# A change to a kernel

A Trainium2 kernel in Tile. Each change is traced through the code before it is run; then its result is given, and at the end why.

## The inputs

From the reference program:

~~~python
D_MODEL = 2048
BATCH = 1
SEQ = 256
DEPTH = 2
GRID_W = 64
CTX_LEN = 256
D_MIX = D_MODEL
SGU_WIDTH = D_MIX // 2
SGU_GROUPS = 8
SGU_GROUP_DIM = SGU_WIDTH // SGU_GROUPS
CHUNK = 128
ATTN_WIDTH = D_MIX - SGU_WIDTH
HEAD_DIM = 128
N_Q_HEADS = ATTN_WIDTH // HEAD_DIM
N_KV_HEADS = 2
KV_WIDTH = N_KV_HEADS * HEAD_DIM
Q_BLOCK = 128
ROPE_THETA = 10000.0
EPS = 1e-6
SPLIT_POINTS = (
    SGU_WIDTH,
    2 * SGU_WIDTH,
    3 * SGU_WIDTH,
    3 * SGU_WIDTH + ATTN_WIDTH,
    3 * SGU_WIDTH + ATTN_WIDTH + KV_WIDTH,
    3 * SGU_WIDTH + ATTN_WIDTH + 2 * KV_WIDTH,
)
KV_START = SPLIT_POINTS[3]
KV_END = SPLIT_POINTS[5]
D_IN = SPLIT_POINTS[5] + ATTN_WIDTH
kernel_name = "hybrid_sgu_gqa_prefix_dit_block"
_drawn_inputs = setup_inputs
def setup_inputs(seed: int = 0) -> dict:
    key = jax.random.key(seed)
    ks = jax.random.split(key, 16)
    f32 = jnp.float32
    nrm = lambda k, shape: jax.random.normal(k, shape, f32)
    return {
        "x": nrm(ks[0], (BATCH, SEQ, D_MODEL)),
        "c": nrm(ks[1], (BATCH, D_MODEL)),
        "ctx": nrm(ks[2], (BATCH, CTX_LEN, D_MODEL)),
        "c_ctx": nrm(ks[3], (D_MODEL,)),
        "norm_w": 1.0 + 0.02 * nrm(ks[4], (DEPTH, D_MODEL)),
        "w_mod": 0.5 * D_MODEL ** -0.5 * nrm(ks[5], (DEPTH, D_MODEL, 3 * D_MODEL)),
        "b_mod": 0.01 * nrm(ks[6], (DEPTH, 3 * D_MODEL)),
        "w_in": D_MODEL ** -0.5 * nrm(ks[7], (DEPTH, D_MODEL, D_IN)),
        "w_sgu": CHUNK ** -0.5 * nrm(ks[8], (DEPTH, SGU_GROUPS, CHUNK, CHUNK)),
        "b_sgu": 1.0 + 0.02 * nrm(ks[9], (DEPTH, SGU_GROUPS, CHUNK)),
        "v_norm_w": 1.0 + 0.02 * nrm(ks[10], (DEPTH, SGU_GROUPS, SGU_GROUP_DIM)),
        "q_norm_w": 1.0 + 0.02 * nrm(ks[11], (DEPTH, HEAD_DIM)),
        "k_norm_w": 1.0 + 0.02 * nrm(ks[12], (DEPTH, HEAD_DIM)),
        "w_out": D_MIX ** -0.5 * nrm(ks[13], (DEPTH, D_MIX, D_MODEL)),
    }
def setup_inputs(seed=0):
    import zlib
    import numpy as np
    out = dict(_drawn_inputs(seed))
    spreads = {}
    factors = {'ctx': 5.516,
     'norm_w': 8.0,
     'b_mod': 6.729,
     'b_sgu': 8.0,
     'v_norm_w': 8.0,
     'q_norm_w': 8.0,
     'k_norm_w': 8.0}
    for name, (base, spread) in spreads.items():
        noise = np.random.default_rng([zlib.crc32(name.encode()), seed]).standard_normal(out[name].shape)
        drawn = base * np.exp(spread * noise) if base else spread * noise
        out[name] = __import__('jax').numpy.asarray(drawn.astype(out[name].dtype))
    for name, factor in factors.items():
        out[name] = (out[name] * factor).astype(out[name].dtype)
    return out
~~~

## The kernel

This version passes the check below.

~~~python
from contextlib import ExitStack
import concourse.bass as bass
import concourse.tile as tile
from concourse import mybir
from concourse._compat import with_exitstack
F32 = mybir.dt.float32
F32R = mybir.dt.float32r
AF = mybir.ActivationFunctionType
ALU = mybir.AluOpType
AX = mybir.AxisListType
PSUM = bass.MemoryType.PSUM
P = 128
D = 2048
KT = D // P
SEQ = 256
CTX = 256
NTOK = SEQ + CTX
D_IN = 5632
EPS = 1e-6
HD = 128
NLAT = SEQ // P
NT = NTOK // P
PE_MODS = 9
NHELD = 3
WAVE = [{2: (0,), 5: (1,), 8: (2,), 11: (3,), 12: (4,)}, {0: (0,), 3: (1,), 5: (2,), 7: (3,), 9: (4,)},
        {0: (0,), 2: (1,), 4: (2,), 6: (3,), 7: (4,)}]
LAT = (0, 1)
CTXT = (2, 3)
@with_exitstack
def mixer_kernel(ctx: ExitStack, tc: tile.TileContext, a, out):
    nc = tc.nc
    V, S, G, T = nc.vector, nc.scalar, nc.gpsimd, nc.tensor
    cp = ctx.enter_context(tc.tile_pool(name="const", bufs=1))
    u8 = ctx.enter_context(tc.tile_pool(name="u8", bufs=13))
    rawp = ctx.enter_context(tc.tile_pool(name="rawp", bufs=3))
    hlp = ctx.enter_context(tc.tile_pool(name="hlp", bufs=3))
    sp = ctx.enter_context(tc.tile_pool(name="small", bufs=2))
    accp = ctx.enter_context(tc.tile_pool(name="accp", bufs=4, space=PSUM))
    modp = ctx.enter_context(tc.tile_pool(name="modp", bufs=1, space=PSUM))
    msp = ctx.enter_context(tc.tile_pool(name="msp", bufs=3, space=PSUM))
    ctx.enter_context(tc.manual_schedule(engines={mybir.EngineType.PE}))
    cnt = [0]
    def nm(s):
        cnt[0] += 1
        return f"{s}_{cnt[0]}"
    def big(shape, dt=F32, s="big"):
        return u8.tile(shape, dt, tag="u8", name=nm(s))
    def ptile(shape, dt, s="pt"):
        return u8.tile(shape, dt, tag="pt", name=nm(s), bufs=2)
    def misc(s="ms"):
        return msp.tile([P, 512], F32, tag="ms", name=nm(s))
    def const(shape, s, dt=F32):
        return cp.tile(shape, dt, tag=s, name=nm(s))
    def small(shape, tag, dt=F32, bufs=None):
        kw = {} if bufs is None else {"bufs": bufs}
        return sp.tile(shape, dt, tag=tag, name=nm(tag), **kw)
    def t2(shape, s, dt=F32):
        return sp.tile(shape, dt, tag="t2", name=nm(s), bufs=8)
    def view(ap, pat, **kw):
        return ap.rearrange(pat, **kw)
    cc = const([P, KT, 2], "cc")
    nc.sync.dma_start(out=cc, in_=a["cc"])
    xT = []
    for g in range(4):
        t_ = big([P, 4, NTOK], s="xT")
        nc.sync.dma_start(out=t_, in_=view(a["xT"][4 * g * P:(4 * g + 4) * P], "(k p) t -> p k t", p=P))
        xT.append(t_)
    ident = const([P, P], "ident")
    G.dma_start(out=ident, in_=a["ident"])
    sel = const([P, 2], "sel")
    G.dma_start(out=sel, in_=a["sel"])
    ones = const([P, P], "ones")
    V.memset(ones, 1.0)
    nhalf = const([P, 16], "nhalf")
    V.memset(nhalf, -0.5)
    sc = const([P, KT, 32], "sc")
    V.memset(sc, 0.0)
    S.activation(sc[:, :, 0:2], cc, AF.Silu)
    def load_bc(dst, row):
        nc.sync.dma_start(out=dst, in_=row.partition_broadcast(P))
    def layer_consts(l):
        L = {"l": l}
        bm = const([P, 3 * KT], f"bm{l}")
        nc.sync.dma_start(out=bm, in_=a["bmt"][l])
        nw = const([P, KT], f"nw{l}")
        nc.sync.dma_start(out=nw, in_=a["nwt"][l])
        b1 = const([P, KT], f"b1{l}")
        V.tensor_scalar(out=b1, in0=bm[:, KT:2 * KT], scalar1=1.0, scalar2=None, op0=ALU.add)
        L["bm"], L["nw"], L["b1"] = bm, nw, b1
        for key in "ABG":
            L[key] = const([P, KT, 2], f"mod{key}{l}")
        return L
    def layer_consts2(l, L):
        vn = const([P, 8], "vn")
        nc.sync.dma_start(out=vn, in_=a["vnt"][l])
        L["vn"] = vn
        cs = t2([P, 2, 2, HD], "cs")
        nc.sync.dma_start(out=cs, in_=a["cossin"])
        for key, wname, scl in (("k", "k_norm_w", None), ("q", "q_norm_w", HD ** -0.5)):
            w = const([P, HD], "w" + key)
            load_bc(w, a[wname][l])
            if scl is not None:
                V.tensor_scalar(out=w, in0=w, scalar1=scl, scalar2=None, op0=ALU.mult)
            C = const([P, NLAT, HD], "C" + key)
            Sn = const([P, NLAT, HD], "S" + key)
            wb = view(w, "p (o d) -> p o d", o=1).broadcast_to([P, NLAT, HD])
            V.tensor_tensor(out=C, in0=cs[:, 0], in1=wb, op=ALU.mult)
            ws4 = view(w, "p (x h d) -> p x h d", x=2, h=2)
            for h in range(2):
                for n in range(NLAT):
                    V.tensor_tensor(
                        out=view(Sn[:, n], "p (x h d) -> p x h d", x=2, h=2)[:, :, h],
                        in0=view(cs[:, 1, n], "p (x h d) -> p x h d", x=2, h=2)[:, :, h],
                        in1=ws4[:, :, 1 - h], op=ALU.mult)
            L["w" + key], L["C" + key], L["S" + key] = w, C, Sn
    def raw_piece(W, col0, g):
        r = rawp.tile([P, 4, 512], F32, tag="raw", name=nm("raw"))
        nc.sync.dma_start(
            out=r, in_=view(W[4 * g * P:(4 * g + 4) * P, col0:col0 + 512], "(k p) n -> p k n", p=P))
        return r
    def split_piece(rs):
        n = rs.shape[1]
        hi = hlp.tile([P, 2, 512], F32R, tag="hi", name=nm("hi"))[:, :n]
        lo = hlp.tile([P, 2, 512], F32R, tag="lo", name=nm("lo"))[:, :n]
        S.copy(hi, rs)
        V.tensor_tensor(out=lo, in0=rs, in1=hi.bitcast(F32), op=ALU.subtract)
        return hi, lo
    def split_pieces(r):
        return [split_piece(r[:, 2 * s:2 * s + 2, :]) for s in range(2)]
    OFF = {"shift": 0, "scale": D, "gate": 2 * D}
    def mod_items(L, parts, on_pe, streams=(0, 1)):
        st = {}
        nb = sum(n for _, _, n in parts)
        wd = nb * P
        def load(g):
            def f():
                r = rawp.tile([P, 4, 512], F32, tag="raw", name=nm("raw"))
                o = 0
                for kind, kt, n in parts:
                    c0 = OFF[kind] + kt * P
                    nc.sync.dma_start(
                        out=r[:, :, o:o + n * P],
                        in_=view(a["w_mod"][L["l"], 4 * g * P:(4 * g + 4) * P, c0:c0 + n * P],
                                 "(k p) n -> p k n", p=P))
                    o += n * P
                st[g] = r
            return f
        def compute(g):
            def f():
                r = st[g]
                if g == 0:
                    if on_pe:
                        st["ps"] = modp.tile([P, 512], F32, tag="mod", name=nm("mod"))
                    else:
                        st["acc"] = {s: t2([P, 512], "macc") for s in streams}
                for j in range(4):
                    kt = 4 * g + j
                    if on_pe:
                        T.matmul(st["ps"][32 * j:32 * j + 32, :wd], sc[:, kt, :], r[:, j, :wd],
                                 start=(g == 0), stop=(g == 3))
                        continue
                    for s in streams:
                        acc = st["acc"][s]
                        if kt == 0:
                            V.tensor_scalar(out=acc, in0=r[:, j, :], scalar1=sc[:, kt, s:s + 1], scalar2=None,
                                            op0=ALU.mult)
                        else:
                            V.scalar_tensor_tensor(out=acc, in0=r[:, j, :], scalar=sc[:, kt, s:s + 1], in1=acc,
                                                   op0=ALU.mult, op1=ALU.add)
                if g == 3 and on_pe:
                    st["part"] = t2([P, 512], "part")[:, :wd]
                    V.tensor_copy(st["part"], st["ps"][:, :wd])
            return f
        def finish():
            p2 = view(misc("ab")[:, 0:8], "p (j c) -> p j c", c=2)
            for j in range(nb):
                js = slice(j * P, (j + 1) * P)
                if on_pe:
                    T.matmul(p2[:, j, :], st["part"][:, js], sel, start=True, stop=True)
                else:
                    for s in streams:
                        T.matmul(p2[:, j, s:s + 1], st["acc"][s][:, js], ones[:, 0:1], start=True, stop=True)
            s0, s1 = streams[0], streams[-1] + 1
            o = 0
            for kind, kt, n in parts:
                src = p2[:, o:o + n, s0:s1]
                o += n
                ks = slice(kt, kt + n)
                def bc(t_, off=0):
                    return view(t_[:, off + kt:off + kt + n], "p (j o) -> p j o", o=1).broadcast_to([P, n, s1 - s0])
                if kind == "shift":
                    V.tensor_tensor(out=L["B"][:, ks, s0:s1], in0=src, in1=bc(L["bm"]), op=ALU.add)
                elif kind == "scale":
                    A_ = L["A"][:, ks, s0:s1]
                    V.tensor_tensor(out=A_, in0=src, in1=bc(L["b1"]), op=ALU.add)
                    V.tensor_tensor(out=A_, in0=A_, in1=bc(L["nw"]), op=ALU.mult)
                else:
                    V.tensor_tensor(out=L["G"][:, ks, s0:s1], in0=src, in1=bc(L["bm"], 2 * KT), op=ALU.add)
        return [load(g) for g in range(4)], [compute(g) for g in range(4)], finish
    def ab_items(L, kt, n, on_pe):
        return mod_items(L, [("shift", kt, n), ("scale", kt, n)], on_pe)
    def gate_items(L, kt, on_pe, streams=(0, 1)):
        return mod_items(L, [("gate", kt, 4)], on_pe, streams)
    tasks = []
    def spawn(gen, wait=0):
        tasks.append([gen, wait])
    def tick():
        for t in list(tasks):
            if t[1] > 0:
                t[1] -= 1
                continue
            try:
                t[1] = (next(t[0]) or 1) - 1
            except StopIteration:
                tasks.remove(t)
    def drain_task(gen):
        for _ in gen:
            pass
    def mod_task(items, k):
        prev = None
        for ld, cmp_, fin in items:
            for g in range(4):
                ld[g]()
                yield k - 2
                if prev:
                    prev[0]()
                    yield 2
                    if prev[1]:
                        prev[1]()
                else:
                    yield 2
                prev = (cmp_[g], fin if g == 3 else None)
        prev[0]()
        yield 2
        prev[1]()
    def three(ps, lh, rh, first, last):
        (lhi, llo), (rhi, rlo) = lh, rh
        T.matmul(ps, lhi, rhi, start=first, stop=False)
        T.matmul(ps, lhi, rlo, start=False, stop=False)
        T.matmul(ps, llo, rhi, start=False, stop=last)
    class Job:
        def __init__(self, W, col0, kind, n, operand, evac, order=(0, 1, 2, 3), pre=None, post=None):
            self.W, self.col0, self.kind, self.n = W, col0, kind, n
            self.operand, self.evac, self.order = operand, evac, order
            self.pre, self.post = pre, post
            self.ps = {}
        def units(self, i, pc):
            kt0 = 4 * self.order[i // 2] + 2 * (i % 2)
            first, last = i == 0, i == 7
            if self.kind == "tok":
                for tt in self.n:
                    if first:
                        self.ps[tt] = accp.tile([P, 512], F32, tag="acc", name=nm("acc"))
                    for k in range(2):
                        three(self.ps[tt], self.operand(kt0 + k, tt), (pc[0][:, k, :], pc[1][:, k, :]),
                              first and k == 0, last and k == 1)
                    if last:
                        self.evac(tt, self.ps[tt])
                    yield
                return
            for fb in range(4):
                if first:
                    self.ps[fb] = accp.tile([P, 512], F32, tag="acc", name=nm("acc"))
                ps = self.ps[fb][:, :self.n]
                fs = slice(fb * P, (fb + 1) * P)
                for k in range(2):
                    three(ps, (pc[0][:, k, fs], pc[1][:, k, fs]), self.operand(kt0 + k),
                          first and k == 0, last and k == 1)
                if last:
                    self.evac(fb, ps)
                if self.n == NTOK or fb % 2:
                    yield
    LOOK = 2
    class Stream:
        def __init__(self, jobs):
            self.jobs = jobs
            self.seq = [(j, i) for j in jobs for i in range(8)]
            self.raw, self.pcs, self.nr, self.ns = {}, {}, 0, 0
        def ahead(self, n):
            while self.ns < min(n + LOOK + 1, len(self.seq)):
                while self.nr < min(self.ns + 4, len(self.seq)):
                    j, i = self.seq[self.nr]
                    if i % 2 == 0:
                        self.raw[self.nr // 2] = raw_piece(j.W, j.col0, j.order[i // 2])
                    self.nr += 1
                r = self.raw[self.ns // 2]
                h = self.ns % 2
                self.pcs[self.ns] = split_piece(r[:, 2 * h:2 * h + 2, :])
                self.ns += 1
        def run(self, first, last):
            for n in range(first, last):
                self.ahead(n)
                j, i = self.seq[n]
                if i == 0 and j.pre:
                    j.pre()
                for _ in j.units(i, self.pcs[n]):
                    tick()
                if i == 7 and j.post:
                    j.post()
    def rstd_of(ss, n, mean_n):
        r = small([P, 16], "rs", bufs=12)[:, :n]
        V.tensor_scalar(out=r, in0=ss, scalar1=1.0 / mean_n, scalar2=EPS, op0=ALU.mult, op1=ALU.add)
        G.tensor_tensor(out=r, in0=r, in1=nhalf[:, :n], op=ALU.pow)
        return r
    def bc_last(ap, n, w):
        return view(ap, "p (h o) -> p h o", o=1).broadcast_to([P, n, w])
    def head_norm(q, n):
        sq = t2([P, 512], "sq")[:, :n * HD]
        S.activation(view(sq, "p (h d) -> p h d", h=n), q, AF.Square)
        ss = small([P, 16], "ss", bufs=12)[:, :n]
        V.tensor_reduce(out=ss, in_=view(sq, "p (h d) -> p h d", h=n), axis=AX.X, op=ALU.add)
        r = rstd_of(ss, n, HD)
        V.tensor_tensor(out=q, in0=q, in1=bc_last(r, n, HD), op=ALU.mult)
    def norm_rope(L, key, q, n, tt):
        head_norm(q, n)
        if tt >= NLAT:
            wb = view(L["w" + key], "p (o d) -> p o d", o=1).broadcast_to([P, n, HD])
            V.tensor_tensor(out=q, in0=q, in1=wb, op=ALU.mult)
            return
        C = view(L["C" + key][:, tt], "p (o d) -> p o d", o=1).broadcast_to([P, n, HD])
        tm = t2([P, 512], "sq")[:, :n * HD]
        t2v = view(tm, "p (h x e d) -> p h x e d", h=n, x=2, e=2)
        qv = view(q, "p h (x e d) -> p h x e d", x=2, e=2)
        Sv = view(L["S" + key][:, tt], "p (o x e d) -> p o x e d", o=1, x=2, e=2)
        for e in range(2):
            V.tensor_tensor(out=t2v[:, :, :, e], in0=qv[:, :, :, 1 - e],
                            in1=Sv[:, :, :, e].broadcast_to([P, n, 2, 32]), op=ALU.mult)
        V.tensor_tensor(out=q, in0=q, in1=C, op=ALU.mult)
        V.tensor_tensor(out=q, in0=q, in1=view(tm, "p (h d) -> p h d", h=n), op=ALU.add)
    def evac_split(hi, lo, ps):
        S.copy(hi, ps)
        V.tensor_tensor(out=lo, in0=ps, in1=hi.bitcast(F32), op=ALU.subtract)
    def attention_task(L, kv, qa, units, done, pace):
        kT = big([P, 2, 2, NTOK], F32R, s="kT")
        kh = [view(kv[:, tt, 0:256], "p (h d) -> p h d", h=2) for tt in range(NT)]
        for tt in range(NT):
            norm_rope(L, "k", kh[tt], 2, tt)
            yield 2
        vs = big([P, 2, NT, 256], F32R, s="vs")
        for tt in range(NT):
            ps = misc("kt")
            for h in range(2):
                T.transpose(out=ps[:, h * P:(h + 1) * P], in_=kh[tt][:, h, :], identity=ident)
            ts = slice(tt * P, (tt + 1) * P)
            evac_split(kT[:, 0, :, ts], kT[:, 1, :, ts], view(ps[:, :256], "p (h d) -> p h d", h=2))
            evac_split(vs[:, 0, tt], vs[:, 1, tt], kv[:, tt, 256:])
            if tt == 0:
                norm_rope(L, "q", qa[units[0][0]][:, units[0][1]], 4, units[0][1])
            yield 1
        pairs = [(hf, tt, pr) for hf, tt in units for pr in range(2)]
        def queries(hf, tt, pr):
            ps = misc("qt")
            for i in range(2):
                T.transpose(out=ps[:, i * P:(i + 1) * P], in_=qa[hf][:, tt, 2 * pr + i, :], identity=ident)
            qT = [small([P, 2, P], f"qT{i}", F32R) for i in range(2)]
            evac_split(qT[0], qT[1], view(ps[:, :256], "p (h d) -> p h d", h=2))
            return qT
        def keys(tt):
            k0 = 0 if tt < NLAT else SEQ
            return k0, NTOK - k0, (NTOK - k0) // P
        def scores(hf, tt, qT, i):
            k0, nk, _ = keys(tt)
            s_ = misc("s")[:, :nk]
            three(s_, (qT[0][:, i], qT[1][:, i]), (kT[:, 0, hf, k0:], kT[:, 1, hf, k0:]), True, True)
            nmx = small([P, 1], "nmx", bufs=4)
            V.tensor_reduce(out=nmx, in_=s_, axis=AX.X, op=ALU.max, negate=True)
            p_ = small([P, 512], "p")[:, :nk]
            sm = small([P, 1], "sm", bufs=4)
            S.activation(p_, s_, AF.Exp, bias=nmx, accum_out=sm)
            V.reciprocal(sm, sm)
            V.tensor_scalar(out=p_, in0=p_, scalar1=sm, scalar2=None, op0=ALU.mult)
            return p_
        def turn(tt, p_, pt, i):
            _, nk, nkt = keys(tt)
            tp = misc("tp")
            for c in range(nkt):
                T.transpose(out=tp[:, c * P:(c + 1) * P], in_=p_[:, c * P:(c + 1) * P], identity=ident)
            evac_split(pt[:, 0, :nkt, i, :], pt[:, 1, :nkt, i, :], view(tp[:, :nk], "p (c q) -> p c q", c=nkt))
        def values(hf, tt, pr, pt):
            k0, _, nkt = keys(tt)
            o = misc("o")
            vc = slice(hf * HD, (hf + 1) * HD)
            for c in range(nkt):
                kt_ = k0 // P + c
                three(o[:, :256], (vs[:, 0, kt_, vc], vs[:, 1, kt_, vc]),
                      (view(pt[:, 0, c], "p h q -> p (h q)"), view(pt[:, 1, c], "p h q -> p (h q)")),
                      c == 0, c == nkt - 1)
            S.copy(qa[hf][:, tt, 2 * pr:2 * pr + 2, :], view(o[:, :256], "p (h q) -> p h q", h=2))
        yield 1
        qT = queries(*pairs[0])
        yield 2
        prev = None
        for n, (hf, tt, pr) in enumerate(pairs):
            pt = ptile([P, 2, 4, 2, P], F32R)
            p0 = scores(hf, tt, qT, 0)
            if pr == 0 and n + 2 < len(pairs):
                nh, nt_, _ = pairs[n + 2]
                norm_rope(L, "q", qa[nh][:, nt_], 4, nt_)
            yield pace[0]
            if prev:
                turn(*prev[1])
            yield pace[1]
            p1 = scores(hf, tt, qT, 1)
            if n + 1 < len(pairs):
                qT = queries(*pairs[n + 1])
            yield pace[2]
            turn(tt, p0, pt, 0)
            if prev:
                values(*prev[0])
            yield pace[3]
            prev = ((hf, tt, pr, pt), (tt, p1, pt, 1))
        yield 1
        turn(*prev[1])
        yield 2
        values(*prev[0])
        done.append(True)
    def gate_evac(func, buf, ntok):
        def f(fb, ps):
            t_ = t2([P, 512], "act")[:, :ntok]
            S.activation(t_, ps, func)
            b = buf[:, :, fb, :]
            V.tensor_tensor(out=b, in0=b, in1=view(t_, "p (n q) -> p n q", q=P), op=ALU.mult)
        return f
    def to_mix(buf, ntok, mk=big):
        hi = mk([P, 4, ntok], F32R, s="mh")
        lo = mk([P, 4, ntok], F32R, s="ml")
        for fb in range(4):
            b = buf[:, :, fb, :]
            h_ = view(hi[:, fb], "p (n q) -> p n q", q=P)
            S.copy(h_, b)
            V.tensor_tensor(out=view(lo[:, fb], "p (n q) -> p n q", q=P), in0=b, in1=h_.bitcast(F32),
                            op=ALU.subtract)
        return hi, lo
    def sgu_v(L, buf, hf, nt):
        def f(tt, ps):
            b = buf[:, tt]
            S.activation(b, view(ps, "p (g d) -> p g d", g=4), AF.Gelu_apprx_tanh)
            head_norm(b, 4)
        return f
    def sgu_consts(l, hf):
        ws = const([P, 4, P], "ws")
        G.dma_start(out=ws, in_=a["wst"][l][:, 4 * hf:4 * hf + 4, :])
        bs = const([P, 4, P], "bs")
        load_bc(view(bs, "p g t -> p (g t)"), view(a["b_sgu"][l, 4 * hf:4 * hf + 4], "g t -> (g t)"))
        return ws, bs
    def sgu_task(L, buf, hf, nt):
        ws, bs = sgu_consts(L["l"], hf)
        yield 5
        for g in range(4):
            gg = 4 * hf + g
            ps = misc("sg")[:, :nt * P]
            for tt in range(nt):
                T.matmul(ps[:, tt * P:(tt + 1) * P], buf[:, tt, g, :], ws[:, g, :], start=True, stop=True)
            V.scalar_tensor_tensor(
                out=buf[:, :, g, :], in0=view(ps, "p (n q) -> p n q", q=P), scalar=L["vn"][:, gg:gg + 1],
                in1=view(bs[:, g, :], "p (o q) -> p o q", o=1).broadcast_to([P, nt, P]),
                op0=ALU.mult, op1=ALU.add)
            yield 1
    def rows_diag(p1, nt):
        r = rstd_of(p1[:, :nt], nt, D)
        dg = t2([P, 512], "dg")
        for t in range(nt):
            V.tensor_scalar(out=dg[:, t * P:(t + 1) * P], in0=ident, scalar1=r[:, t:t + 1], scalar2=None,
                            op0=ALU.mult)
        return dg
    def rows_bc(dg, nt):
        pb = misc("rsb")
        for t in range(nt):
            ts = slice(t * P, (t + 1) * P)
            T.matmul(pb[:, ts], ones, dg[:, ts], start=True, stop=True)
        return pb[:, :nt * P]
    def rstd_rows(sums, n):
        nt = n // P
        p1 = misc("rs1")
        for t in range(nt):
            T.matmul(p1[:, t:t + 1], sums[:, t * P:(t + 1) * P], ones[:, 0:1], start=True, stop=True)
        return rows_bc(rows_diag(p1, nt), nt)
    def add_square(acc, xs, first):
        if first:
            S.activation(acc, xs, AF.Square)
            return
        q_ = t2([P, 512], "q2")[:, :xs.shape[-1]]
        S.activation(q_, xs, AF.Square)
        V.tensor_tensor(out=acc, in0=acc, in1=q_, op=ALU.add)
    def modulate(L, kt, stream, xs, rb, hi, lo):
        sl = slice(stream, stream + 1)
        t_ = t2([P, 512], "hm")[:, :xs.shape[-1]]
        V.scalar_tensor_tensor(out=t_, in0=xs, scalar=L["A"][:, kt, sl], in1=rb, op0=ALU.mult, op1=ALU.mult)
        S.activation(hi, t_, AF.Identity, bias=L["B"][:, kt, sl])
        V.scalar_tensor_tensor(out=lo, in0=t_, scalar=L["B"][:, kt, sl], in1=hi.bitcast(F32),
                               op0=ALU.add, op1=ALU.subtract)
    U0, VS0, ZA0, Q0, KV0, ZB0 = 0, 1024, 2048, 3072, 4096, 4608
    LATS, CTXS = slice(0, SEQ), slice(SEQ, NTOK)
    L0 = layer_consts(0)
    GROUPS = [(0,), (1,)] + [(k, k + 1) for k in range(2, KT, 2)]
    mods = [ab_items(L0, g[0], len(g), True) for g in GROUPS]
    for g in range(3):
        mods[0][0][g]()
    sums0 = t2([P, 512], "sums")
    for kt in range(KT):
        add_square(sums0, xT[kt // 4][:, kt % 4, :], kt == 0)
    rb0 = t2([P, 512], "rb")
    S.copy(rb0, rstd_rows(sums0, NTOK))
    for g in range(4):
        if g == 3:
            mods[0][0][g]()
        mods[0][1][g]()
    mods[0][2]()
    H = [None] * KT
    kv0 = big([P, NT, 512], s="kv")
    qa0 = [big([P, NT, 4, P], s="qa") for _ in range(2)]
    dst0 = [(KV0, kv0)] + [(Q0 + 512 * i, view(qa0[i], "p n h d -> p n (h d)")) for i in range(2)]
    hg = None
    for gi, grp in enumerate(GROUPS):
        n = len(grp)
        for kt in grp:
            if kt % 4 == 0:
                hg = (big([P, 4, NTOK], F32R, s="hh"), big([P, 4, NTOK], F32R, s="hl"))
            H[kt] = (hg[0][:, kt % 4, :], hg[1][:, kt % 4, :])
            for s, ts in ((0, LATS), (1, CTXS)):
                modulate(L0, kt, s, xT[kt // 4][:, kt % 4, ts], rb0[:, ts], H[kt][0][:, ts], H[kt][1][:, ts])
        pcs = []
        r = big([P, 4, 512], s="raw")
        for ci, (c0, _) in enumerate(dst0):
            if ci == 2:
                r = rawp.tile([P, 4, 512], F32, tag="raw", name=nm("raw"))
            rs = r[:, 2 * (ci % 2):2 * (ci % 2) + n, :]
            nc.sync.dma_start(
                out=rs, in_=view(a["w_in"][0, grp[0] * P:(grp[0] + n) * P, c0:c0 + 512], "(k p) n -> p k n", p=P))
            pcs.append(split_piece(rs))
        nxt = mods[gi + 1] if gi + 1 < len(GROUPS) else None
        if nxt:
            for f in nxt[0]:
                f()
        sched = WAVE[min(gi, len(WAVE) - 1)]
        for u in range(3 * NT + 1):
            if nxt:
                for f in sched.get(u, ()):
                    (nxt[2] if f == 4 else nxt[1][f])()
            if u == 3 * NT:
                break
            ci, tt = divmod(u, NT)
            dst = dst0[ci][1]
            ps = accp.tile([P, 512], F32, tag="acc", name=nm("acc"))
            ts = slice(tt * P, (tt + 1) * P)
            for kk, kt in enumerate(grp):
                three(ps, (H[kt][0][:, ts], H[kt][1][:, ts]), (pcs[ci][0][:, kk, :], pcs[ci][1][:, kk, :]),
                      kk == 0, kk == n - 1)
            if gi == 0:
                S.copy(dst[:, tt], ps)
            else:
                V.tensor_tensor(out=dst[:, tt], in0=ps, in1=dst[:, tt], op=ALU.add)
        if gi == 2:
            layer_consts2(0, L0)
            L1 = layer_consts(1)
    def rhs0(kt):
        return H[kt]
    def lhs0(kt, tt):
        ts = slice(tt * P, (tt + 1) * P)
        return H[kt][0][:, ts], H[kt][1][:, ts]
    w0 = a["w_in"][0]
    S2, MIX, done0 = [None, None], {}, []
    spawn(attention_task(L0, kv0, qa0, [(hf, tt) for hf in range(2) for tt in range(NT)], done0, (1, 1, 1, 2)))
    spawn(mod_task([ab_items(L1, 2 * c, 2, c < PE_MODS) for c in range(8)]
                   + [gate_items(L0, 4 * c, PE_MODS > 8) for c in range(4)], 7))
    def sgu_job0(hf):
        def pre():
            S2[hf] = big([P, NT, 4, P], s="s2")
        def post():
            spawn(sgu_task(L0, S2[hf], hf, NT))
        return Job(w0, VS0 + 512 * hf, "tok", range(NT), lhs0,
                   lambda tt, ps: sgu_v(L0, S2[hf], hf, NT)(tt, ps), pre=pre, post=post)
    def gate_job0(col0, func, buf, post=None):
        return Job(w0, col0, "feat", NTOK, rhs0, lambda fb, ps: gate_evac(func, buf(), NTOK)(fb, ps), post=post)
    def mix_post(g, buf, mk=big):
        def f():
            assert done0
            MIX[g] = to_mix(buf(), NTOK, mk)
        return f
    def mix0(kt):
        return MIX[kt // 4][0][:, kt % 4, :], MIX[kt // 4][1][:, kt % 4, :]
    x1 = [[None, None], [None, None]]
    sums1 = []
    def load_x1():
        MIX[1] = to_mix(S2[1], NTOK)
        sums1.append(view(t2([P, 512], "sums1"), "p (s t) -> p s t", s=2))
        for s, ts in ((0, LATS), (1, CTXS)):
            for i in range(2):
                x1[s][i] = big([P, 8, SEQ], s="x1")
                G.dma_start(out=x1[s][i], in_=view(a["xT"][8 * i * P:(8 * i + 8) * P, ts], "(k p) t -> p k t", p=P))
    def resid(L, kt, s, ps):
        xs = x1[s][kt // 8][:, kt % 8, :]
        V.scalar_tensor_tensor(out=xs, in0=ps, scalar=L["G"][:, kt, s:s + 1], in1=xs, op0=ALU.mult, op1=ALU.add)
        return xs
    def resid_sq(kt, s, ps):
        add_square(sums1[0][:, s], resid(L0, kt, s, ps), kt == 0)
    def out_job0(cn):
        def ev(fb, ps):
            for s, ts in ((0, LATS), (1, CTXS)):
                resid_sq(4 * cn + fb, s, ps[:, ts])
        return Job(a["w_out"][0], 512 * cn, "feat", NTOK, mix0, ev, order=(2, 3, 0, 1),
                   post=(lambda: layer_consts2(1, L1)) if cn == 0 else None)
    GELU, SILU = AF.Gelu_apprx_tanh, AF.Silu
    jobs = [
        sgu_job0(0),
        gate_job0(U0, GELU, lambda: S2[0]),
        gate_job0(ZA0, SILU, lambda: S2[0]),
        gate_job0(ZB0, SILU, lambda: qa0[0], mix_post(2, lambda: qa0[0], ptile)),
        gate_job0(ZB0 + 512, SILU, lambda: qa0[1], mix_post(3, lambda: qa0[1])),
        sgu_job0(1),
        gate_job0(U0 + 512, GELU, lambda: S2[1], mix_post(0, lambda: S2[0])),
        gate_job0(ZA0 + 512, SILU, lambda: S2[1], load_x1),
        out_job0(0), out_job0(1), out_job0(2), out_job0(3),
    ]
    w1 = a["w_in"][1]
    h1 = [None, None]
    qkv1 = {}
    def rhs1(kt):
        return h1[0][kt // 8][:, kt % 8, :], h1[0][2 + kt // 8][:, kt % 8, :]
    def lhs1(kt, tt):
        hh = h1[tt // NLAT]
        ts = slice((tt % NLAT) * P, (tt % NLAT + 1) * P)
        return hh[kt // 8][:, kt % 8, ts], hh[2 + kt // 8][:, kt % 8, ts]
    def q_job1(hf):
        def pre():
            if hf == 0:
                qkv1["q"] = big([P, 2, NLAT, 4, P], s="qa")
        def ev(tt, ps):
            S.copy(view(qkv1["q"][:, hf, tt], "p h d -> p (h d)"), ps)
        return Job(w1, Q0 + 512 * hf, "tok", LAT, lhs1, ev, pre=pre)
    done1, S3, MX = [], [], {}
    def kv_pre1():
        qkv1["kv"] = big([P, NT, 512], s="kv")
    def kv_post1():
        q = qkv1["q"]
        spawn(attention_task(L1, qkv1["kv"], [q[:, 0], q[:, 1]], [(hf, tt) for hf in range(2) for tt in LAT], done1, (2, 1, 2, 3)))
    def sgu_job1(hf):
        def pre():
            if hf == 0:
                S3.append(big([P, 2, NLAT, 4, P], s="s2"))
            else:
                spawn(mod_task([gate_items(L1, 4 * c, False, (0,)) for c in range(4)], 7))
        def post():
            spawn(sgu_task(L1, S3[0][:, hf], hf, NLAT))
        return Job(w1, VS0 + 512 * hf, "tok", LAT, lhs1,
                   lambda tt, ps: sgu_v(L1, S3[0][:, hf], hf, NLAT)(tt, ps), pre=pre, post=post)
    def gate_job1(col0, func, buf, g=None):
        def post():
            if g is None:
                return
            assert g < 2 or done1
            MX[g] = to_mix(buf(), SEQ)
        return Job(w1, col0, "feat", SEQ, rhs1, lambda fb, ps: gate_evac(func, buf(), SEQ)(fb, ps), post=post)
    def mix1(kt):
        return MX[kt // 4][0][:, kt % 4, :], MX[kt // 4][1][:, kt % 4, :]
    def out_job1(cn):
        def ev(fb, ps):
            kt = 4 * cn + fb
            nc.sync.dma_start(out=out[kt * P:(kt + 1) * P, :], in_=resid(L1, kt, 0, ps))
        return Job(a["w_out"][1], 512 * cn, "feat", SEQ, mix1, ev)
    jobs += [q_job1(0), q_job1(1), Job(w1, KV0, "tok", range(NT), lhs1,
                                      lambda tt, ps: S.copy(qkv1["kv"][:, tt], ps), pre=kv_pre1, post=kv_post1)]
    for hf in range(2):
        jobs += [sgu_job1(hf), gate_job1(U0 + 512 * hf, GELU, lambda hf=hf: S3[0][:, hf]),
                 gate_job1(ZA0 + 512 * hf, SILU, lambda hf=hf: S3[0][:, hf], hf)]
    jobs += [gate_job1(ZB0 + 512 * hf, SILU, lambda hf=hf: qkv1["q"][:, hf], 2 + hf) for hf in range(2)]
    jobs += [out_job1(cn) for cn in range(4)]
    st = Stream(jobs)
    n3 = 8 * 11
    st.run(0, n3)
    pl = [[accp.tile([P, 512], F32, tag="acc", name=nm("acc")) for _ in range(2)] for _ in range(2)]
    def last_unit(n, s, ts):
        _, i = st.seq[n]
        kt0 = 4 * (2, 3, 0, 1)[i // 2] + 2 * (i % 2)
        pc = st.pcs[n]
        for fb in range(4):
            o_ = pl[s][fb // 2][:, (fb % 2) * SEQ:(fb % 2 + 1) * SEQ]
            fs = slice(fb * P, (fb + 1) * P)
            for k in range(2):
                m = mix0(kt0 + k)
                three(o_, (pc[0][:, k, fs], pc[1][:, k, fs]), (m[0][:, ts], m[1][:, ts]),
                      i == 0 and k == 0 and fb % 2 == 0, i == 7 and k == 1 and fb % 2 == 1)
            if fb % 2:
                tick()
    def next_task(s):
        if s:
            yield 8
        for fb in range(4):
            resid_sq(12 + fb, s, pl[s][fb // 2][:, (fb % 2) * SEQ:(fb % 2 + 1) * SEQ])
        yield 6 if s else 2
        p1 = misc("rs1")
        for t in range(NLAT):
            T.matmul(p1[:, t:t + 1], sums1[0][:, s, t * P:(t + 1) * P], ones[:, 0:1], start=True, stop=True)
        dg = rows_diag(p1, NLAT)
        yield 2
        rb = t2([P, 512], "rb1")[:, :SEQ]
        S.copy(rb, rows_bc(dg, NLAT))
        hs = [None] * 4
        h1[s] = hs
        for kt in range(KT):
            if kt % 8 == 0:
                hs[kt // 8] = big([P, 8, SEQ], F32R, s="h1")
                hs[2 + kt // 8] = big([P, 8, SEQ], F32R, s="h1")
            modulate(L1, kt, s, x1[s][kt // 8][:, kt % 8, :], rb, hs[kt // 8][:, kt % 8, :],
                     hs[2 + kt // 8][:, kt % 8, :])
            if kt > 1:
                yield 1
    both = ((0, LATS), (1, CTXS))
    for n in range(n3, n3 + 8 - NHELD):
        st.ahead(n)
        for s, ts in both:
            last_unit(n, s, ts)
    for s, ts in both:
        for n in range(n3 + 8 - NHELD, n3 + 8):
            st.ahead(n)
            last_unit(n, s, ts)
        spawn(next_task(s))
    while h1[0] is None:
        tick()
    st.run(n3 + 8, len(st.seq))
    assert not tasks
def _layout(inputs):
    import numpy as np
    f = lambda k: np.ascontiguousarray(inputs[k])
    x, c, ctx, c_ctx = f("x"), f("c"), f("ctx"), f("c_ctx")
    per_part = lambda v, n: np.ascontiguousarray(v.reshape(v.shape[0], n, P).transpose(0, 2, 1))
    ar = {}
    ar["xT"] = np.ascontiguousarray(np.concatenate([x.reshape(SEQ, D), ctx.reshape(CTX, D)], axis=0).T)
    ar["cc"] = np.ascontiguousarray(np.stack([c.reshape(KT, P).T, c_ctx.reshape(KT, P).T], axis=-1))
    ar["w_mod"], ar["w_in"], ar["w_out"] = f("w_mod"), f("w_in"), f("w_out")
    b_mod = f("b_mod")
    ar["bmt"] = per_part(b_mod, 3 * KT)
    ar["nwt"] = per_part(f("norm_w"), KT)
    ar["wst"] = np.ascontiguousarray(f("w_sgu").transpose(0, 3, 1, 2))
    ar["b_sgu"] = f("b_sgu")
    ar["vnt"] = np.ascontiguousarray(f("v_norm_w").transpose(0, 2, 1))
    ar["q_norm_w"], ar["k_norm_w"] = f("q_norm_w"), f("k_norm_w")
    ar["ident"] = np.eye(P, dtype=np.float32)
    sel = np.zeros((P, 2), np.float32)
    for j in range(4):
        for s in range(2):
            sel[32 * j + s, s] = 1.0
    ar["sel"] = sel
    half = HD // 4
    inv = np.float32(10000.0) ** (-np.arange(0, HD // 2, 2, dtype=np.float32) / np.float32(HD // 2))
    t = np.arange(SEQ)
    ang_r = (t // 64).astype(np.float32)[:, None] * inv[None, :]
    ang_c = (t % 64).astype(np.float32)[:, None] * inv[None, :]
    ang = np.concatenate([ang_r, ang_r, ang_c, ang_c], axis=-1)
    sign = np.concatenate([-np.ones(half), np.ones(half), -np.ones(half), np.ones(half)]).astype(np.float32)
    cs = np.stack([np.cos(ang), np.sin(ang) * sign]).astype(np.float32)
    ar["cossin"] = np.ascontiguousarray(cs.reshape(2, NLAT, P, HD).transpose(2, 0, 1, 3))
    return ar
def kernel(**inputs):
    import numpy as np
    import concourse.bacc as bacc
    from concourse.bass_utils import run_bass_kernel_spmd
    nc = bacc.Bacc("TRN2", target_bir_lowering=False, num_devices=1)
    arrays, a = {}, {}
    for k, v in _layout(inputs).items():
        arrays["in_" + k] = v
        a[k] = nc.dram_tensor("in_" + k, v.shape, mybir.dt.from_np(v.dtype), kind="ExternalInput").ap()
    out = nc.dram_tensor("out", (D, SEQ), F32, kind="ExternalOutput").ap()
    with tile.TileContext(nc) as tc:
        mixer_kernel(tc, a, out)
    r = run_bass_kernel_spmd(nc, [arrays], core_ids=[0])
    return np.ascontiguousarray(r.results[0]["out"].T).reshape(1, SEQ, D)
~~~

## The check

Each version is built for the chip and then run in the instruction-level simulator with its race detector on. The run must end, and the outputs must be finite and agree with the reference within bounds. A version can fail by a data race, a semaphore race, a deadlock, NaN or inf, wrong values, a read of memory that it has not written, or a refusal by the build. The simulator fills memory that was never written with NaN and refuses most reads of bytes that still belong to an earlier tile. Tile gives a tile its slot at its first write; tiles of one tag take their slots in the order in which the code first writes them, while other ready work may be reordered; a deadlock over slots is found when the kernel is built.

## Change 1, to the kernel above

~~~diff
--- before.py
+++ after.py
@@ -20,8 +20,8 @@
 HD = 128
 NLAT = SEQ // P
 NT = NTOK // P
-PE_MODS = 9
 NHELD = 3
+PACES = (7, 7, 10)
 WAVE = [{2: (0,), 5: (1,), 8: (2,), 11: (3,), 12: (4,)}, {0: (0,), 3: (1,), 5: (2,), 7: (3,), 9: (4,)},
         {0: (0,), 2: (1,), 4: (2,), 6: (3,), 7: (4,)}]
 LAT = (0, 1)
@@ -55,7 +55,7 @@
         kw = {} if bufs is None else {"bufs": bufs}
         return sp.tile(shape, dt, tag=tag, name=nm(tag), **kw)
     def t2(shape, s, dt=F32):
-        return sp.tile(shape, dt, tag="t2", name=nm(s), bufs=8)
+        return sp.tile(shape, dt, tag="t2", name=nm(s), bufs=5)
     def view(ap, pat, **kw):
         return ap.rearrange(pat, **kw)
     cc = const([P, KT, 2], "cc")
@@ -125,82 +125,79 @@
         S.copy(hi, rs)
         V.tensor_tensor(out=lo, in0=rs, in1=hi.bitcast(F32), op=ALU.subtract)
         return hi, lo
-    def split_pieces(r):
-        return [split_piece(r[:, 2 * s:2 * s + 2, :]) for s in range(2)]
-    OFF = {"shift": 0, "scale": D, "gate": 2 * D}
-    def mod_items(L, parts, on_pe, streams=(0, 1)):
+    def mod_items(L, kt0, n):
         st = {}
-        nb = sum(n for _, _, n in parts)
-        wd = nb * P
+        wd = 2 * n * P
         def load(g):
             def f():
-                r = rawp.tile([P, 4, 512], F32, tag="raw", name=nm("raw"))
-                o = 0
-                for kind, kt, n in parts:
-                    c0 = OFF[kind] + kt * P
+                st[g] = rawp.tile([P, 4, 512], F32, tag="raw", name=nm("raw"))
+                for o, c0 in ((0, kt0 * P), (n * P, D + kt0 * P)):
                     nc.sync.dma_start(
-                        out=r[:, :, o:o + n * P],
-                        in_=view(a["w_mod"][L["l"], 4 * g * P:(4 * g + 4) * P, c0:c0 + n * P],
-                                 "(k p) n -> p k n", p=P))
-                    o += n * P
-                st[g] = r
+                        out=st[g][:, :, o:o + n * P],
+                        in_=view(a["w_mod0"][4 * g * P:(4 * g + 4) * P, c0:c0 + n * P], "(k p) n -> p k n", p=P))
             return f
         def compute(g):
             def f():
-                r = st[g]
                 if g == 0:
-                    if on_pe:
-                        st["ps"] = modp.tile([P, 512], F32, tag="mod", name=nm("mod"))
-                    else:
-                        st["acc"] = {s: t2([P, 512], "macc") for s in streams}
+                    st["ps"] = modp.tile([P, 512], F32, tag="mod", name=nm("mod"))
                 for j in range(4):
-                    kt = 4 * g + j
-                    if on_pe:
-                        T.matmul(st["ps"][32 * j:32 * j + 32, :wd], sc[:, kt, :], r[:, j, :wd],
-                                 start=(g == 0), stop=(g == 3))
-                        continue
-                    for s in streams:
-                        acc = st["acc"][s]
-                        if kt == 0:
-                            V.tensor_scalar(out=acc, in0=r[:, j, :], scalar1=sc[:, kt, s:s + 1], scalar2=None,
-                                            op0=ALU.mult)
-                        else:
-                            V.scalar_tensor_tensor(out=acc, in0=r[:, j, :], scalar=sc[:, kt, s:s + 1], in1=acc,
-                                                   op0=ALU.mult, op1=ALU.add)
-                if g == 3 and on_pe:
+                    T.matmul(st["ps"][32 * j:32 * j + 32, :wd], sc[:, 4 * g + j, :], st[g][:, j, :wd],
+                             start=(g == 0), stop=(g == 3))
+                if g == 3:
                     st["part"] = t2([P, 512], "part")[:, :wd]
                     V.tensor_copy(st["part"], st["ps"][:, :wd])
             return f
         def finish():
             p2 = view(misc("ab")[:, 0:8], "p (j c) -> p j c", c=2)
-            for j in range(nb):
-                js = slice(j * P, (j + 1) * P)
-                if on_pe:
-                    T.matmul(p2[:, j, :], st["part"][:, js], sel, start=True, stop=True)
-                else:
-                    for s in streams:
-                        T.matmul(p2[:, j, s:s + 1], st["acc"][s][:, js], ones[:, 0:1], start=True, stop=True)
-            s0, s1 = streams[0], streams[-1] + 1
-            o = 0
-            for kind, kt, n in parts:
-                src = p2[:, o:o + n, s0:s1]
-                o += n
-                ks = slice(kt, kt + n)
-                def bc(t_, off=0):
-                    return view(t_[:, off + kt:off + kt + n], "p (j o) -> p j o", o=1).broadcast_to([P, n, s1 - s0])
-                if kind == "shift":
-                    V.tensor_tensor(out=L["B"][:, ks, s0:s1], in0=src, in1=bc(L["bm"]), op=ALU.add)
-                elif kind == "scale":
-                    A_ = L["A"][:, ks, s0:s1]
-                    V.tensor_tensor(out=A_, in0=src, in1=bc(L["b1"]), op=ALU.add)
-                    V.tensor_tensor(out=A_, in0=A_, in1=bc(L["nw"]), op=ALU.mult)
-                else:
-                    V.tensor_tensor(out=L["G"][:, ks, s0:s1], in0=src, in1=bc(L["bm"], 2 * KT), op=ALU.add)
+            for j in range(2 * n):
+                T.matmul(p2[:, j, :], st["part"][:, j * P:(j + 1) * P], sel, start=True, stop=True)
+            mod_ab(L, p2[:, :n], p2[:, n:2 * n], kt0, n)
         return [load(g) for g in range(4)], [compute(g) for g in range(4)], finish
-    def ab_items(L, kt, n, on_pe):
-        return mod_items(L, [("shift", kt, n), ("scale", kt, n)], on_pe)
-    def gate_items(L, kt, on_pe, streams=(0, 1)):
-        return mod_items(L, [("gate", kt, 4)], on_pe, streams)
+    def bc_s(t_, o, n, ns):
+        return view(t_[:, o:o + n], "p (j o) -> p j o", o=1).broadcast_to([P, n, ns])
+    def mod_ab(L, shift, scale, kt0, n):
+        ks = slice(kt0, kt0 + n)
+        V.tensor_tensor(out=L["B"][:, ks], in0=shift, in1=bc_s(L["bm"], kt0, n, 2), op=ALU.add)
+        V.tensor_tensor(out=L["A"][:, ks], in0=scale, in1=bc_s(L["b1"], kt0, n, 2), op=ALU.add)
+        V.tensor_tensor(out=L["A"][:, ks], in0=L["A"][:, ks], in1=bc_s(L["nw"], kt0, n, 2), op=ALU.mult)
+    def mod_task(row0, ng, ns, pace, finish):
+        part = small([P, 32, 2, 4], "mpart", bufs=1)
+        junk = modp.tile([P, 512], F32, tag="mod", name=nm("junk"))
+        seq = [(q, g) for q in range(4) for g in range(ng)]
+        def load(q, g):
+            r = rawp.tile([P, 4, 512], F32, tag="raw", name=nm("raw"))
+            r0 = row0 + 512 * g
+            nc.sync.dma_start(out=r, in_=view(a["w_modt"][r0:r0 + 512, 512 * q:512 * q + 512],
+                                              "(b p) k -> p b k", p=P))
+            return r
+        r = None
+        for i, (q, g) in enumerate(seq):
+            if r is None:
+                r = load(q, g)
+            if g == 0:
+                scb = small([P, 2, 512], "scb", bufs=1)
+                G.dma_start(out=view(scb, "p s k -> p (s k)"), in_=a["ccr"][q].partition_broadcast(P))
+                S.activation(scb, scb, AF.Silu)
+                yield 4
+            nxt = load(*seq[i + 1]) if i + 1 < len(seq) else None
+            yield pace - 4
+            for b_ in range(4):
+                for s_ in range(ns):
+                    V.scalar_tensor_tensor(
+                        out=junk, in0=r[:, b_, :], scalar=1.0, in1=scb[:, s_, :], op0=ALU.mult, op1=ALU.mult,
+                        accum_out=part[:, 4 * g + b_, s_, q:q + 1])
+                yield 1
+            r = nxt
+        tot = small([P, 32, 2], "mtot", bufs=1)[:, :4 * ng, :ns]
+        V.tensor_reduce(out=tot, in_=part[:, :4 * ng, :ns, :], axis=AX.X, op=ALU.add)
+        finish(tot)
+    def mod_gate(L, ns):
+        return lambda tot: V.tensor_tensor(out=L["G"][:, :, 0:ns], in0=tot, in1=bc_s(L["bm"], 2 * KT, KT, ns),
+                                           op=ALU.add)
+    def mod_rest(paces):
+        yield from mod_task(0, 4, 2, paces[0], mod_gate(L0, 2))
+        yield from mod_task(D, 8, 2, paces[1], lambda tot: mod_ab(L1, tot[:, :KT], tot[:, KT:], 0, KT))
+        yield from mod_task(3 * D, 4, 1, paces[2], mod_gate(L1, 1))
     tasks = []
     def spawn(gen, wait=0):
         tasks.append([gen, wait])
@@ -213,26 +210,6 @@
                 t[1] = (next(t[0]) or 1) - 1
             except StopIteration:
                 tasks.remove(t)
-    def drain_task(gen):
-        for _ in gen:
-            pass
-    def mod_task(items, k):
-        prev = None
-        for ld, cmp_, fin in items:
-            for g in range(4):
-                ld[g]()
-                yield k - 2
-                if prev:
-                    prev[0]()
-                    yield 2
-                    if prev[1]:
-                        prev[1]()
-                else:
-                    yield 2
-                prev = (cmp_[g], fin if g == 3 else None)
-        prev[0]()
-        yield 2
-        prev[1]()
     def three(ps, lh, rh, first, last):
         (lhi, llo), (rhi, rlo) = lh, rh
         T.matmul(ps, lhi, rhi, start=first, stop=False)
@@ -493,7 +470,7 @@
     LATS, CTXS = slice(0, SEQ), slice(SEQ, NTOK)
     L0 = layer_consts(0)
     GROUPS = [(0,), (1,)] + [(k, k + 1) for k in range(2, KT, 2)]
-    mods = [ab_items(L0, g[0], len(g), True) for g in GROUPS]
+    mods = [mod_items(L0, g[0], len(g)) for g in GROUPS]
     for g in range(3):
         mods[0][0][g]()
     sums0 = t2([P, 512], "sums")
@@ -561,8 +538,7 @@
     w0 = a["w_in"][0]
     S2, MIX, done0 = [None, None], {}, []
     spawn(attention_task(L0, kv0, qa0, [(hf, tt) for hf in range(2) for tt in range(NT)], done0, (1, 1, 1, 2)))
-    spawn(mod_task([ab_items(L1, 2 * c, 2, c < PE_MODS) for c in range(8)]
-                   + [gate_items(L0, 4 * c, PE_MODS > 8) for c in range(4)], 7))
+    spawn(mod_rest(PACES))
     def sgu_job0(hf):
         def pre():
             S2[hf] = big([P, NT, 4, P], s="s2")
@@ -638,8 +614,6 @@
         def pre():
             if hf == 0:
                 S3.append(big([P, 2, NLAT, 4, P], s="s2"))
-            else:
-                spawn(mod_task([gate_items(L1, 4 * c, False, (0,)) for c in range(4)], 7))
         def post():
             spawn(sgu_task(L1, S3[0][:, hf], hf, NLAT))
         return Job(w1, VS0 + 512 * hf, "tok", LAT, lhs1,
@@ -727,7 +701,12 @@
     ar = {}
     ar["xT"] = np.ascontiguousarray(np.concatenate([x.reshape(SEQ, D), ctx.reshape(CTX, D)], axis=0).T)
     ar["cc"] = np.ascontiguousarray(np.stack([c.reshape(KT, P).T, c_ctx.reshape(KT, P).T], axis=-1))
-    ar["w_mod"], ar["w_in"], ar["w_out"] = f("w_mod"), f("w_in"), f("w_out")
+    ar["w_in"], ar["w_out"] = f("w_in"), f("w_out")
+    w_mod = f("w_mod")
+    ar["w_mod0"] = np.ascontiguousarray(w_mod[0, :, :2 * D])
+    ar["w_modt"] = np.ascontiguousarray(np.concatenate([w_mod[0, :, 2 * D:].T, w_mod[1].T]))
+    ar["ccr"] = np.ascontiguousarray(
+        np.stack([c.reshape(4, D // 4), c_ctx.reshape(4, D // 4)], axis=1).reshape(4, D // 2))
     b_mod = f("b_mod")
     ar["bmt"] = per_part(b_mod, 3 * KT)
     ar["nwt"] = per_part(f("norm_w"), KT)
~~~

### Trace

1. The hunks in order.
 - Constants: `PE_MODS` goes, `PACES = (7, 7, 10)` comes.
 - `t2`: SBUF tag "t2" goes from 8 to 5 slots.
 - `mod_items` is cut to the PE path for shift and scale, and reads `w_mod0`. `bc_s` and `mod_ab` are added.
 - The new `mod_task` uses tags "mpart", "mtot", "scb" (one slot each), "raw", and PSUM tag "mod" for `junk`. `mod_gate` and `mod_rest` are added.
 - The old `mod_task`, `drain_task` and `split_pieces` go, and the spawns change.
 - `_layout` makes `w_mod0`, `w_modt`, `ccr`.

2. Names. Does anything still use a removed one? `ab_items`, `gate_items` and `PE_MODS` occurred only in lines that the diff alters. `a["w_mod"]` occurred only in the old `load`. `L0` and `L1` are closure variables of `mixer_kernel`; both are bound before `spawn(mod_rest(PACES))`, `L1` in the `gi == 2` branch. Closed.

3. Layout. `w_modt` stacks `w_mod[0, :, 2 * D:].T` (rows 0 to 2047, gate of layer 0) over `w_mod[1].T` (rows 2048 to 8191). Task 1 has row0 = 0 and ng = 4, covering 0 to 2047. Task 2 has row0 = 2048 and ng = 8, covering shift and scale of layer 1. Task 3 has row0 = 6144 and ng = 4, covering its gate. Row `row0 + 512*g + 128*b + p` goes to `part[p, 4g+b]`, so kt = 4g+b, the order of `bmt`. In task 2, `tot[:, :KT]` is shift and `tot[:, KT:]` is scale, as `mod_ab` takes them. `ccr[q]` holds 512 values of c, then 512 of c_ctx, matching `scb[:, s_, :]` with k = 512q on. `w_mod0` has 4096 columns and `D + kt0 * P` finds scale. Closed.

4. Are all parts written before the reduce? The writes go to `part[:, 4 * g + b_, s_, q:q + 1]` for q 0..3, g below ng, b 0..3, s below ns. Task 3 writes only s = 0, and the reduce reads `[:4*ng, :ns]`, so the unwritten s = 1 is not touched. Its gate writes `G[:, :, 0:1]`; layer 1 calls only `resid(L1, kt, 0, ps)`. Closed.

5. Operand legality. The new instruction reads `r` and `scb` in SBUF and writes fp32 `junk` to PSUM, with a [P, 1] fp32 accumulator in SBUF. The Trainium skill's PSUM page allows VectorE 4-byte writes to PSUM, and limits only PSUM inputs to one; here there is none. Both SBUF inputs start at partition 0, so the different-quadrant hang does not apply. What does the accumulator sum? No printed line spells out its reduction for this instruction; an fp32 sum over the free dimension is the reading that the code's use requires. That remains a small uncertainty, not a fault shown.

6. `junk` and banks. accp 4, modp 1 and msp 3 make the eight banks, unchanged. `junk` takes the "mod" slot after the last `st["ps"]` was copied out by `V.tensor_copy(st["part"], ...)`; the prologue emits all of that before any tick. No matmul writes "mod" afterwards. The three `junk` tiles follow each other in one generator. A PE write beside a DVE write in that bank is ordered by the slot release. Closed.

7. Tick count: does each finish come, in code order, before its reader? Each (q, g) costs `pace - 4` plus four ticks, which is pace, and each q adds 4. Task 1: 16·7+16 = 128. Task 2: 32·7+16 = 240. Task 3: 16·10+16 = 176. The first resume is tick 1, so the finishes fall at ticks 129, 369 and 545.
 - Each layer-0 job has 8 pieces of 4 ticks, 32. `out_job0(0)` starts after 8 jobs, 256 ticks; it first reads `L0["G"]` later than that. 129 is earlier.
 - Eleven jobs make 352. The next five pieces take 2·2 ticks each, reaching 372; three more for s = 0 reach 378. `next_task(0)` runs its residual at 379, yields 2 and 2, and modulates with `L1["A"]` at 383. 369 is earlier, by 14 ticks.
 - s = 1 ends at 384. Layer 1 then spends 32 on q, 32 on kv, 96 on the sgu and gate jobs, 32 on ZB; `out_job1(0)` starts at 576. 545 is earlier. `assert not tasks` comes after 640.
 All three close by count.

8. Slots of "t2", now 5. Can a holder wait on a sixth tile? In the prologue `sums0`, then passing `q2`, then `dg`, then `rb0`. In the wave: `rb0`, one `part` (its `finish` comes before the next group's modulates), passing `hm`, and `cs` at gi == 2, which only VectorE consumes. In the attention phase `sq`, `tm` and `act` are passing. The old `macc` tiles, the long holders, are gone, and the new task takes no "t2" slot. The tightest place is the layer change: `sums1`, `rb1` of s = 0, then `q2` and `hm`, then `dg` of s = 1, then the second `rb1`. `sums1` is last read by the `p1` matmuls, before `dg` is written. So at most three tiles are held long while one or two pass, and the passing ones need only ScalarE and VectorE work whose inputs already exist. No cycle.

9. "raw", 3 slots, shared with the stream. The mod task may hold `r` and `nxt`, two of three. A stream piece behind them waits for the STTs on `r`; those need `scb` (GpSimd DMA, then Silu), `junk` and `part`, none of which depends on the stream's raw tile or on the stream's PE work. The next `scb` waits for the previous q's STTs, which are earlier in code. A stream tile is freed by `split_piece`, whose hi/lo slots are freed by earlier PE work. That earlier PE work needs earlier pieces and also tiles written earlier in code, among them `L0["G"]` and the `h1` tiles, which rest on earlier steps of the mod task. No cycle.

10. Single-slot tags across tasks. "mpart" of task 2 is first written after task 1's reduce; "mtot" is read by `finish` before the next reduce. In-place `S.activation(scb, scb, AF.Silu)` is ordered after the DMA by Tile. Space: added 1024+256+4096 = 5376 bytes, freed 3·2048 = 6144, so the total shrinks.

11. Weighing. No fault was found on any schedule. The riskiest new access is `modulate` reading `L1["A"]` and `L1["B"]` at tick 383, closed by `mod_ab` at tick 369; next is the unprinted meaning of `accum_out`. The forecast is a pass.

Verdict before the run: it passes the check (chance of passing: 83 in 100).

### Result

The version passed the check.

## Why change 1 passed

A near version read memory that it had not written, or went out of bounds:

~~~text
RuntimeError: Attempt to read data for sbuf tensor modG1_152_665 (id: 111) accessed memory that's uninitialized
~~~

From that version to this one:

~~~diff
--- before.py
+++ after.py
@@ -22,4 +22,5 @@
 NT = NTOK // P
 NHELD = 3
+PACES = (7, 7, 10)
 WAVE = [{2: (0,), 5: (1,), 8: (2,), 11: (3,), 12: (4,)}, {0: (0,), 3: (1,), 5: (2,), 7: (3,), 9: (4,)},
         {0: (0,), 2: (1,), 4: (2,), 6: (3,), 7: (4,)}]
@@ -194,7 +195,8 @@
         return lambda tot: V.tensor_tensor(out=L["G"][:, :, 0:ns], in0=tot, in1=bc_s(L["bm"], 2 * KT, KT, ns),
                                            op=ALU.add)
-    def mod_l1(row0, pace0, pace1):
-        yield from mod_task(0, 4, 2, pace0, mod_gate(L0, 2))
-        yield from mod_task(row0, 8, 2, pace1, lambda tot: mod_ab(L1, tot[:, :KT], tot[:, KT:], 0, KT))
+    def mod_rest(paces):
+        yield from mod_task(0, 4, 2, paces[0], mod_gate(L0, 2))
+        yield from mod_task(D, 8, 2, paces[1], lambda tot: mod_ab(L1, tot[:, :KT], tot[:, KT:], 0, KT))
+        yield from mod_task(3 * D, 4, 1, paces[2], mod_gate(L1, 1))
     tasks = []
     def spawn(gen, wait=0):
@@ -209,7 +211,4 @@
             except StopIteration:
                 tasks.remove(t)
-    def drain_task(gen):
-        for _ in gen:
-            pass
     def three(ps, lh, rh, first, last):
         (lhi, llo), (rhi, rlo) = lh, rh
@@ -540,5 +539,5 @@
     S2, MIX, done0 = [None, None], {}, []
     spawn(attention_task(L0, kv0, qa0, [(hf, tt) for hf in range(2) for tt in range(NT)], done0, (1, 1, 1, 2)))
-    spawn(mod_l1(D, 7, 7))
+    spawn(mod_rest(PACES))
     def sgu_job0(hf):
         def pre():
@@ -616,6 +615,4 @@
             if hf == 0:
                 S3.append(big([P, 2, NLAT, 4, P], s="s2"))
-            else:
-                spawn(mod_task(3 * D, 4, 1, 7, mod_gate(L1, 1)))
         def post():
             spawn(sgu_task(L1, S3[0][:, hf], hf, NLAT))
~~~

The place most easily broken is layer 1's gate, `L1["G"]`, which `out_job1` reads through `resid(L1, kt, 0, ps)`. The new `mod_task` calls `finish(tot)` only once, after all sixteen (q, g) steps, so every column of G stays unwritten until the end. The code must emit that write before the first read, because a tile read earlier in code order has no writer to wait for.

In the passing version `yield from mod_task(3 * D, 4, 1, paces[2], mod_gate(L1, 1))` follows layer 1's shift and scale directly: it starts at tick 369 and finishes at 545. `out_job1(0)` starts after 576 ticks, and its first evacuation comes after 590.

The near version spawned the same task in the `pre` of `sgu_job1(1)`, after 496 ticks. At pace 7 it needs 16·7 + 16 = 128 ticks, so it finishes at 625, after that first read. Its message names `modG1` as uninitialized, and the differing lines remove exactly this spawn.

The kernel before the change also spawned there, but with four `gate_items`, each with its own `fin`: they end at ticks 532, 560, 588 and 611, before the reads after 590, 606, 622 and 638. The deciding rule comes from the code's order and the message.

The trace in hindsight. The decisive step is 7: it counts each `finish` against its reader, and 129, 369 and 545 against 256, 383 and 576 recount correctly, the 14-tick margin included. The near version's fault is the one that this count excludes. Step 5 rested on a guess about `accum_out`; the simulator pass settles that the sum is as the code needs there, and settles nothing about the chip. Step 11 ranked the 14-tick read of `L1["A"]` as riskiest. That margin holds, while the near run failed at G, which step 7 had also closed.

To carry over. When a task that finished its result block by block is rewritten to finish once at the end, count the ticks from its spawn to that single write against the first reader in code order.
